# A change to a kernel

A Trainium2 kernel in Tile. Each change is traced through the code before it is run; then its result is given, and at the end why.

## The inputs

From the reference program:

~~~python
D_MODEL = 1024
BATCH = 1
SEQ = 512
DEPTH = 1
D_MIX = D_MODEL
D_ATTN = D_MIX // 2
D_LRU = D_MIX - D_ATTN
HEAD_DIM = 64
V_DIM = 2 * HEAD_DIM
N_ATTN_HEADS = D_ATTN // V_DIM
N_LRU_BLOCKS = 8
LRU_BLOCK = D_LRU // N_LRU_BLOCKS
CONV_WIDTH = 4
CONV_PAD = (CONV_WIDTH // 2, CONV_WIDTH - 1 - CONV_WIDTH // 2)
LRU_C = 8.0
MIX_IN = 3 * D_ATTN + 2 * D_LRU
D_FF = ((8 * D_MODEL // 3 + 127) // 128) * 128
ROPE_THETA = 10000.0
Q_BLOCK = 128
EPS = 1e-6
N_SUB = 3
_first_inputs = first_inputs
_narrow_inputs = first_inputs
DEPTH_2 = 2
GRID_W = 64
CTX_LEN = 256
N_Q_HEADS = 8
N_KV_HEADS = 2
Q_PER_KV = N_Q_HEADS // N_KV_HEADS
ATTN_WIDTH = N_Q_HEADS * HEAD_DIM
KV_WIDTH = N_KV_HEADS * HEAD_DIM
POOL_WINDOWS = (2, 4, 8, 16)
POOL_GROUP = 128
POOL_WIDTH = POOL_GROUP * len(POOL_WINDOWS)
SG_GROUPS = 4
SG_GROUP_WIDTH = 128
SG_CHUNK = 128
SG_WIDTH = SG_GROUPS * SG_GROUP_WIDTH
CONV_WIDTH_2 = 512
CONV_K = 3
EVEN_IN = ATTN_WIDTH + 2 * KV_WIDTH + POOL_WIDTH
TOP_K = 2
def setup_inputs(seed=0):
    out = dict(first_inputs(seed))
    for name, value in second_inputs(seed + 1).items():
        if name != "x":
            out[name + "_2"] = value
    return out
def setup_inputs(seed=0):
    import zlib
    import numpy as np
    out = dict(_drawn_inputs(seed))
    spreads = {}
    factors = {'ctx_2': 5.707,
     'q_gain_2': 8.0,
     'k_gain_2': 8.0,
     'sg_gain_2': 4.797,
     'router_g_b_2': 23.122,
     'router_e_b_2': 24.818,
     'sg_b_2': 3.463}
    for name, (base, spread) in spreads.items():
        noise = np.random.default_rng([zlib.crc32(name.encode()), seed]).standard_normal(out[name].shape)
        drawn = base * np.exp(spread * noise) if base else spread * noise
        out[name] = __import__('jax').numpy.asarray(drawn.astype(out[name].dtype))
    for name, factor in factors.items():
        out[name] = (out[name] * factor).astype(out[name].dtype)
    return out
~~~

## The kernel

This version passes the check below. Parts that the changes do not touch are left out, as marked.

~~~python
from contextlib import ExitStack
import numpy as np
import concourse.bass as bass
import concourse.tile as tile
from concourse import mybir
F32 = mybir.dt.float32
F32R = mybir.dt.float32r
BF16 = mybir.dt.bfloat16
FP16 = mybir.dt.float16
I32 = mybir.dt.int32
AF = mybir.ActivationFunctionType
OP = mybir.AluOpType
AX = mybir.AxisListType
PSUM = bass.MemoryType.PSUM
ET = mybir.EngineType
P = 128
D = 1024
S = 512
KD = D // P
EPS = 1e-6
DFF = 2816
NF = DFF // P
FF_PARTS = (7, 6, 6, 3)
NE = 16
NX = 3
NBLK = 23
NROW = 2 * S
NOROW = 2048.0
NWROW = NE * 6 * P
LAMBDA_INIT = 0.8 - 0.6 * float(np.exp(-0.3 * 0))
VEC = {}
_o = 0
for _n, _w in (
    ("b_ada", 72), ("norm_g", 48), ("mod_b", 96), ("n1g", 16), ("n2g", 16), ("conv_w", 16), ("conv_b", 4),
    ("lru_b", 16), ("lru_lam", 8), ("subln", 1), ("q_gain", 1), ("k_gain", 1), ("pool_scale", 4),
    ("conv2_w", 12), ("rbias", 2), ("invf", 1),
):
    VEC[_n] = (_o, _w)
    _o += _w
NVEC = _o
MAT = {n: i for i, n in enumerate(("ident", "perm1", "perm2", "bd64", "ones1024", "ones128"))}
MC = {}
_o = 0
for _n, _w in (("iota", 128), ("prio", 4), ("one16", 16), ("tok", 8), ("wrow", 6)):
    MC[_n] = _o
    _o += _w
NMC = _o
def halves():
    return (slice(0, 256), slice(256, 512))
class Prog:
    def __init__(self, tc, A, ctx, nk4=27, nhf=5, nraw=3, nw=10, nmv=3):
        self.tc, self.nc, self.A = tc, tc.nc, A
        self.n = 0
        self.cp = ctx.enter_context(tc.tile_pool(name="cp", bufs=1))
        self.k4p = ctx.enter_context(tc.tile_pool(name="k4", bufs=nk4))
        self.rawp = ctx.enter_context(tc.tile_pool(name="raw", bufs=nraw))
        self.wp = ctx.enter_context(tc.tile_pool(name="w", bufs=nw))
        self.mvp = ctx.enter_context(tc.tile_pool(name="mv", bufs=nmv))
        self.hfp = ctx.enter_context(tc.tile_pool(name="hf", bufs=nhf))
        self.smp = ctx.enter_context(tc.tile_pool(name="sm", bufs=2))
        self.psp = ctx.enter_context(tc.tile_pool(name="ps", bufs=1, space=PSUM))
        self.dr = ctx.enter_context(tc.tile_pool(name="dr", bufs=1, space=bass.MemoryType.DRAM))
        self.bgq = []
        self.fixed = None
    def nm(self, s):
        self.n += 1
        return f"{s}_{self.n}"
    def k4(self, dt=F32, s="k4"):
        if self.fixed is not None:
            n = self.roles[s] = self.roles.get(s, -1) + 1
            if (s, n) not in self.fixed:
                self.fixed[s, n] = self.k4p.tile([P, 1024], dt, name=self.nm(s), tag="k4")
            return self.fixed[s, n]
        return self.k4p.tile([P, 1024], dt, name=self.nm(s), tag="k4")
    def raw(self):
        return self.rawp.tile([P, 1024], F32, name=self.nm("raw"), tag="raw")
    def w(self):
        return self.wp.tile([P, 1024], F32R, name=self.nm("w"), tag="w")
    def aux(self, dt=F32, s="aux"):
        return self.mvp.tile([P, 1024], dt, name=self.nm(s), tag="mv")
    def hf(self, dt=F32, s="hf"):
        return self.hfp.tile([P, 256], dt, name=self.nm(s), tag="hf")
    def sq(self):
        return self.hfp.tile([P, 256], F32, name=self.nm("sq"), tag="sq", bufs=3)
    def acc(self):
        return self.hfp.tile([P, 256], F32, name=self.nm("acc"), tag="acc", bufs=2)
    def pg(self, dt=F32, s="pg"):
        return self.hfp.tile([P, 512], dt, name=self.nm(s), tag="pg", bufs=5)
    def sm(self, w, dt=F32, tag=None, bufs=2, p=P):
        return self.smp.tile([p, w], dt, name=self.nm("sm"), tag=tag or f"s{w}", bufs=bufs)
    def cst(self, w, dt=F32, s="c"):
        n = self.nm(s)
        return self.cp.tile([P, w], dt, name=n, tag=n)
    def psa(self, dt=F32):
        return self.psp.tile([P, 512], dt, name=self.nm("pa"), tag="pa", bufs=3)
    def pst(self):
        return self.psp.tile([P, 512], F32, name=self.nm("pt"), tag="pt", bufs=1)
    def psb(self, dt=F32):
        return self.psp.tile([P, 1024], dt, name=self.nm("pb"), tag="pb", bufs=2)
    def vec(self, name, i=0, n=1):
        o = VEC[name][0] + i
        return self.vecs[:, o:o + n]
    def mat(self, name):
        i = MAT[name]
        return self.mats[:, i * P:(i + 1) * P]
    def soon(self, n=400):
        return self.tc.high_priority(offset=n)
    def hilo(self, src, hi, lo):
        self.nc.scalar.copy(hi, src)
        self.nc.vector.tensor_sub(lo, src, hi.bitcast(F32))
    def mm3(self, p, wh, wl, xh, xl, start, stop):
        mm = self.nc.tensor.matmul
        mm(p, wh, xh, start=start, stop=False)
        mm(p, wh, xl, start=False, stop=False)
        mm(p, wl, xh, start=False, stop=stop)
    def wload(self, src, a, w, where="ww"):
        raw = self.raw()
        hi, lo = ({"w": self.w, "k": lambda: self.k4(F32R, "wk"), "a": lambda: self.aux(F32R)}[c]() for c in where)
        n = a * w
        dst = raw[:, :n]
        if a > 1:
            dst = dst.rearrange("p (a w) -> p a w", a=a)
        self.nc.sync.dma_start(dst, src)
        self.hilo(raw[:, :n], hi[:, :n], lo[:, :n])
        return hi, lo
    def wchunk(self, arr, i, where="ww"):
        return self.wload(arr[i], 1, arr.shape[-1], where)
    def setup(self):
        nc, A = self.nc, self.A
        self.x = []
        xt = [self.k4(F32, "x") for _ in range(4)]
        srep = self.k4(F32, "srep")
        nc.sync.dma_start(srep, A["c_rep"][0])
        self.s1 = srep
        nc.scalar.activation(srep, srep, AF.Silu)
        self.vecs = self.cst(NVEC)
        nc.sync.dma_start(self.vecs, A["vecs"])
        self.mats = self.cst(len(MAT) * P)
        nc.sync.dma_start(self.mats, A["mats"])
        for i in range(4):
            nc.sync.dma_start(xt[i], A["xT"][i])
        self.set_x(xt)
        self.xs = self.dr.tile([4, P, 1024], F32, name="xs", tag="xs")
        self.eps = self.cst(1)
        nc.vector.memset(self.eps, EPS)
    def set_x(self, tiles):
        self.xt = tiles
        self.x = [t[:, j * 512:(j + 1) * 512] for t in tiles for j in range(2)]
    def spill_x(self):
        for i, t in enumerate(self.xt):
            self.nc.sync.dma_start(self.xs[i], t)
        self.xt = self.x = None
    def load_x(self):
        tiles = [self.k4(F32, "x") for _ in range(4)]
        for i, t in enumerate(tiles):
            self.nc.sync.dma_start(t, self.xs[i])
        self.set_x(tiles)
    def mv_group(self, arr, g, outs, now=False):
        def step(m):
            def go():
                if now:
                    w = self.k4(F32, "mv")
                else:
                    w = self.aux()
                self.nc.sync.dma_start(w, arr[g * 8 + m])
                for i, (s, dst) in enumerate(outs):
                    last = i == len(outs) - 1
                    junk = w if last else self.k4(F32, "junk")
                    self.nc.vector.scalar_tensor_tensor(
                        junk, w, 1.0, s, op0=OP.mult, op1=OP.mult, accum_out=dst[:, m:m + 1])
# ... lines 171 to 176 left out
    def bg(self, n):
        for _ in range(min(n, len(self.bgq))):
            self.bgq.pop(0)()
    def bg_flush(self):
        self.bg(len(self.bgq))
    def queue(self, fn):
        self.bgq.append(fn)
    def gvec(self, s="gv"):
        return self.cst(8, F32, s)
    def rstd_into(self, out, t, m, ps, n):
        nc = self.nc
        nc.scalar.activation(out, ps, AF.Abs_reciprocal_sqrt, bias=self.eps[:, 0:1], scale=1.0)
        nc.vector.tensor_scalar(m, ps, EPS, -0.5, op0=OP.add, op1=OP.mult)
        nc.vector.tensor_mul(t, out, out)
        nc.vector.tensor_mul(t, t, m)
        nc.vector.scalar_tensor_tensor(out, t, 1.5, out, op0=OP.add, op1=OP.mult)
    def rstd_half(self, acc):
        p = self.pst()
        self.nc.tensor.matmul(p[:, :256], self.mat("ones1024"), acc, start=True, stop=True)
        r, t, m = self.hf(), self.hf(), self.hf()
        self.rstd_into(r, t, m, p[:, :256], 256)
        return r
    def sq_add(self, src, acc, first):
        nc = self.nc
        if first:
            nc.scalar.square(acc, src)
        else:
            s = self.sq()
            nc.scalar.square(s, src)
            nc.gpsimd.tensor_add(acc, acc, s)
    def prenorm(self, hs, acc, G, sh, h, x=None):
        nc = self.nc
        x = x or self.x
        r = self.rstd_half(acc)
        for k in range(KD):
            t = self.hf()
            nc.vector.tensor_mul(t, x[k][:, hs], r)
            if isinstance(h[k], tuple):
                hi, lo = h[k]
                nc.scalar.activation(t, t, AF.Identity, bias=sh[:, k:k + 1], scale=G[:, k:k + 1])
                self.hilo(t, hi[:, hs], lo[:, hs])
            else:
                nc.vector.tensor_scalar(h[k][:, hs], t, G[:, k:k + 1], sh[:, k:k + 1], op0=OP.mult, op1=OP.add)
    def postnorm(self, hs, acc, y, Gp):
        nc = self.nc
        r = self.rstd_half(acc)
        acc2 = self.acc()
        for m in range(KD):
            t = self.hf()
            nc.vector.tensor_mul(t, y[m][:, hs], r)
            xm = self.x[m][:, hs]
            nc.vector.scalar_tensor_tensor(xm, t, Gp[:, m:m + 1], xm, op0=OP.mult, op1=OP.add)
            self.sq_add(xm, acc2, m == 0)
        return acc2
    def alloc_split(self, n=KD):
        out = []
        for i in range(0, n, 2):
            a, b = self.k4(F32R, "hh"), self.k4(F32R, "hl")
            for j in range(2):
                if i + j < n:
                    out.append((a[:, j * 512:(j + 1) * 512], b[:, j * 512:(j + 1) * 512]))
        return out
    def alloc_f32(self, n=KD):
        out = []
        for i in range(0, n, 2):
            a = self.k4(F32, "pg")
            out += [a[:, 0:512], a[:, 512:1024]][:n - i]
        return out
    def ffn(self, h, win, wout, boundary, split=2, bg=0):
# ... lines 246 to 248 left out
        for part, nf in enumerate(FF_PARTS):
# ... lines 250 to 252 left out
            def gate_up(pair, at, cols, n):
# ... lines 254 to 261 left out
                with self.soon():
                    sv = self.pg()[:, :n]
                    nc.scalar.activation(sv, pg[:, :n], AF.Silu)
                    nc.vector.tensor_mul(sv, sv, pu[:, :n])
                    self.hilo(sv, ah, al)
            last = part == len(FF_PARTS) - 1
            first = fs if last else fs[:split] if part == 0 else []
            pairs = []
            if last:
                self.bg_flush()
            for i, f in enumerate(first):
                pairs.append((self.wchunk(win, 2 * f), self.wchunk(win, 2 * f + 1, "kk" if i > 1 else "ww")))
            act = [self.k4(F32R, "act") for f in first]
            if last:
                dn = [self.wchunk(wout[part], i, "ka") for i in range(nf)]
                for hs in halves():
                    for pr, at in zip(pairs, act):
                        gate_up(pr, at, hs, 256)
                    acc = self.acc()
# ... lines 281 to 292 left out
                continue
            for hs in halves() if first else ():
                for pr, at in zip(pairs, act):
                    gate_up(pr, at, hs, 256)
            self.bg(bg * len(first))
            for f in fs[len(first):]:
                at = self.k4(F32R, "act")
                act.append(at)
                gate_up((self.wchunk(win, 2 * f), self.wchunk(win, 2 * f + 1)), at, slice(0, 512), 512)
                self.bg(bg)
            if y is None:
                y = self.alloc_f32()
            for m in range(KD):
# ... lines 306 to 310 left out
                if part == 0:
                    nc.scalar.copy(y[m], py)
                else:
                    nc.vector.tensor_add(y[m], y[m], py)
    def proj_steps(self, p, w, h, cols=slice(0, 512)):
        wh, wl = w
        for k in range(KD):
            ks = slice(k * P, (k + 1) * P)
            self.mm3(p, wh[:, ks], wl[:, ks], h[k][0][:, cols], h[k][1][:, cols], k == 0, k == KD - 1)
            if k % 2 == 1:
                yield 1.3
    def proj(self, *a):
        for _ in self.proj_steps(*a):
            pass
    @staticmethod
    def weave(*streams):
        live = [[0.0, t, g] for g, t in streams]
        while live:
            s = min(live, key=lambda v: v[0] / v[1])
            try:
                s[0] += next(s[2])
            except StopIteration:
                live.remove(s)
    def halfwise(self, items, h, hs):
        for w, evac in items:
            p = self.psa()[:, :256]
            self.proj(p, w, h, hs)
            with self.soon():
                evac(hs, p)
    def tok_half(self, wt, h, hs):
        pp = self.psb()
        out = []
        for b in range(2):
            bs = slice(hs.start + b * P, hs.start + (b + 1) * P)
            p = pp[:, b * 512:b * 512 + 512]
            for k in range(KD):
                wh, wl = wt[k // 2]
                ws = slice((k % 2) * 512, (k % 2) * 512 + 512)
                self.mm3(p, h[k][0][:, bs], h[k][1][:, bs], wh[:, ws], wl[:, ws], k == 0, k == KD - 1)
            out.append(p)
        return out
    def out_proj(self, srcs, arr, evac, done):
        mix = self.alloc_split()
        for k in range(KD):
            self.hilo(srcs[k], mix[k][0], mix[k][1])
        self.load_x()
        wt = [self.wchunk(arr, m, "kk" if m > 4 else "ww") for m in range(KD)]
        for hs in halves():
            acc = self.acc()
            for m in range(KD):
                py = self.psa()[:, :256]
                self.proj(py, wt[m], mix, hs)
                evac(m, hs, py, acc)
            done(hs, acc, mix)
    def rope_tables(self):
        nc = self.nc
        cs = self.k4(F32, "cs")
        pos = self.k4(I32, "pos")
        nc.sync.dma_start(pos[:, :512], self.A["pos"])
        w = self.k4(F32, "ang")
        ang, kk = w[:, :512], w[:, 512:]
# ... lines 372 to 390 left out
        return cs
    def rope(self, src, perm, cos, sin, hi, lo):
        nc = self.nc
        n = src.shape[-1]
        pp = self.psa()[:, :n]
        nc.tensor.matmul(pp, self.mat(perm), src, start=True, stop=True)
        t, u = self.pg()[:, :n], self.pg()[:, :n]
        nc.gpsimd.tensor_mul(t, src, cos)
        nc.vector.tensor_mul(u, pp, sin)
        nc.vector.tensor_add(t, t, u)
        self.hilo(t, hi, lo)
# ... lines 402 to 437 left out
    def lru_chunk(self, c, A, wg, h, arr, iy, rec):
        nc = self.nc
        if A is None:
            A = self.k4(F32, "xc")
# ... lines 442 to 449 left out
        B = self.k4(F32R, "xcs")
        xh, xl = B[:, :512], B[:, 512:]
        self.hilo(xc, xh, xl)
        T = []
# ... lines 454 to 482 left out
        py = self.psa()
# ... lines 484 to 489 left out
        nc.vector.scalar_tensor_tensor(g, g, 1.0, py, op0=OP.add, op1=OP.mult)
# ... lines 491 to 507 left out
        wt = [(self.k4(F32R, "wth"), self.k4(F32R, "wtl")) for _ in range(1)]
# ... lines 509 to 527 left out
        def flip(n, pe):
            pt = self.psa()
            for c in range(4):
                nc.tensor.transpose(pt[:, c * P:(c + 1) * P], pe[:, c * P:(c + 1) * P], self.mat("ident"))
            dst = [t.rearrange("p (c q) -> p c q", c=4)[:, :, (n % 2) * P:(n % 2 + 1) * P] for t in wt[-1]]
            self.hilo(pt.rearrange("p (c q) -> p c q", c=4), dst[0], dst[1])
        def values(half):
            for c in range(4):
                e = slice(hd * P, hd * P + P)
                el = slice(512 + e.start, 512 + e.stop)
                ks = slice(c * 256, c * 256 + 256)
                self.mm3(po[:, half * 256:half * 256 + 256], v[c][:, e], v[c][:, el], wt[-1][0][:, ks], wt[-1][1][:, ks], c == 0, c == 3)
# ... lines 540 to 561 left out
    def mixer1(self, h, cs, evac, done):
        nc, A = self.nc, self.A
        arr = A["mix_in"]
        X = [self.k4(F32, "xc") for _ in range(2)]
# ... lines 566 to 581 left out
        wg = self.wchunk(A["lru_g"], 0)
# ... lines 583 to 588 left out
            def others():
                nonlocal wg, rec
                c = i + 1
                if c < 4:
                    yield from self.diff_qk(c, arr, h, cs, qk[c])
                    if c == 2:
                        wg = self.wchunk(A["lru_g"], 1)
                        rec += self.alloc_f32(2)
                    yield from self.lru_chunk(c, X[c] if c < 2 else None, wg, h, arr, 4 + c, rec[c])
            self.weave((self.diff_head(i, *qk[i], v, att[i]), 11.0), (others(), 25.0))
        self.out_proj(att + rec, A["mix_out"], evac, done)
    def head_norm(self, ps, gain, n):
        nc = self.nc
        sq = self.pg()[:, :n]
        nc.scalar.square(sq, ps)
        pm = self.psa()[:, :n]
        nc.tensor.matmul(pm, self.mat("bd64"), sq, start=True, stop=True)
        r, t = self.pg()[:, :n], self.pg()[:, :n]
        self.rstd_into(r, t, sq, pm, n)
        nc.vector.scalar_tensor_tensor(t, ps, gain, r, op0=OP.mult, op1=OP.mult)
        return t
    def even_mixer(self, h, get_hc, evac, done):
        nc, A = self.nc, self.A
        arr = A["even_in"]
# ... lines 613 to 628 left out
        def put_v(s, n, blk):
            pt = self.psa()[:, :n]
            for b in range(n // P):
                nc.tensor.transpose(pt[:, b * P:(b + 1) * P], s[:, b * P:(b + 1) * P], self.mat("ident"))
            o = slice(blk * P, blk * P + n)
            self.hilo(pt, vh[:, o], vl[:, o])
# ... lines 635 to 649 left out
        def project_q(c):
            if c < 2:
                p = sq[c]
            else:
                p = self.psa()
                yield from self.proj_steps(p, self.wchunk(arr, 2 + c), h)
            q = self.k4(F32R, "q")
            self.rope(self.head_norm(p, self.vec("q_gain"), 512), "perm2", cos, sin, q[:, :512], q[:, 512:])
            qs.append(q)
            yield 1.7
# ... lines 660 to 665 left out
            def heads():
                yield from self.gqa_head(qs[c], slice(0, 64), kv, outs[c])
                yield from self.gqa_head(qs[c], slice(64, 128), kv, outs[c])
            def others():
                if c < 3:
                    yield from project_q(c + 1)
                yield from self.pool_chunk(c, arr, h, pw, edge, pools[c])
            self.weave((heads(), 21.0), (others(), 12.8 if c < 3 else 6.0))
        self.out_proj(outs + pools, A["even_out"], evac, done)
    def gqa_head(self, q, r, kv, out):
# ... lines 676 to 679 left out
        wt = []
        def scores(n):
# ... lines 682 to 684 left out
            for ks in (slice(0, 512), slice(512, 768)):
                self.mm3(sc[:, ks], q[r, qs], q[r, ql], kh[r, ks], kl[r, ks], True, True)
            mx, l = self.sm(1, tag="mx2", bufs=3), self.sm(1, tag="l2", bufs=3)
            nc.vector.tensor_reduce(mx, sc[:, :768], axis=AX.X, op=OP.max)
# ... lines 689 to 694 left out
        def flip(n, pe):
            th, tl, tx = wt[-1]
            pt, pc = self.psa(), self.psa()
            for b in range(6):
                dst = pt[:, b * P:(b + 1) * P] if b < 4 else pc[:, (b - 4) * P:(b - 3) * P]
                nc.tensor.transpose(dst, pe[:, b * P:(b + 1) * P], self.mat("ident"))
            js = slice((n % 2) * P, (n % 2 + 1) * P)
            self.hilo(v3(pt, 4), v3(th, 4)[:, :, js], v3(tl, 4)[:, :, js])
            tx4 = v3(tx, 4)
            self.hilo(v3(pc[:, :256], 2), tx4[:, 0:2, js], tx4[:, 2:4, js])
        def values(half):
            th, tl, tx = wt[-1]
            for b in range(6):
                vs = slice(b * P, (b + 1) * P)
                if b < 4:
                    mh, ml = th[:, b * 256:(b + 1) * 256], tl[:, b * 256:(b + 1) * 256]
                else:
                    mh, ml = tx[:, (b - 4) * 256:(b - 3) * 256], tx[:, (b - 2) * 256:(b - 1) * 256]
                self.mm3(po[:, half * 256:half * 256 + 256], vh[:, vs], vl[:, vs], mh, ml, b == 0, b == 5)
        pe = scores(0)
        yield 1.0
        for n in range(1, 5):
            ne = scores(n) if n < 4 else None
            yield 1.0
            if n % 2 == 1:
                wt.append(tuple(self.k4(F32R, "pt") for _ in range(3)))
            flip(n - 1, pe)
            yield 0.7
# ... lines 723 to 725 left out
            pe = ne
        nc.scalar.copy(out[r, :], po[r, :])
    def pool_chunk(self, g, arr, h, pw, edge, out):
        nc = self.nc
# ... lines 730 to 732 left out
        X = self.k4(F32, "px")
        T = [self.k4(F32, "py") for _ in range(min(g + 1, 2))]
        nc.gpsimd.memset(X[:, 0:8], 0.0)
        nc.gpsimd.memset(X[:, 520:528], 0.0)
        nc.scalar.copy(X[:, 8:520], p)
        src, lo, hi = X, 0, 528
        for lvl in range(g + 1):
            a, b = (1, 0) if lvl == 0 else (1 << (lvl - 1), 1 << (lvl - 1))
            lo, hi = lo + a, hi - b
            dst = T[lvl % 2]
            nc.gpsimd.tensor_add(dst[:, lo:hi], src[:, lo - a:hi - a], src[:, lo + b:hi + b])
            src = dst
        w2 = win // 2
        nc.gpsimd.tensor_mul(src[:, 8:8 + w2], src[:, 8:8 + w2], edge[:, g * 16:g * 16 + w2])
        nc.gpsimd.tensor_mul(src[:, 520 - w2:520], src[:, 520 - w2:520], edge[:, g * 16 + 16 - w2:g * 16 + 16])
        d = self.pg()
        nc.vector.scalar_tensor_tensor(d, src[:, 8:520], 1.0 / win, X[:, 8:520], op0=OP.mult, op1=OP.subtract)
        t = self.k4(F32R, "pd")
        self.hilo(d, t[:, :512], t[:, 512:])
        py = self.psa()
        ws = slice(g * P, (g + 1) * P)
        self.mm3(py, pw[0][:, ws], pw[1][:, ws], t[:, :512], t[:, 512:], True, True)
        nc.vector.tensor_scalar(out, py, self.vec("pool_scale", g), None, op0=OP.mult)
        yield 0.7
    def odd_mixer(self, h, evac, done):
        nc, A = self.nc, self.A
        arr = A["odd_in"]
        yc, yd = self.alloc_f32(4), self.alloc_f32(4)
        sgc = self.k4(F32, "sgc")
        nc.sync.dma_start(sgc, A["sg_rep"])
        sgb, sgg = sgc[:, :512], sgc[:, 512:]
        z0 = [self.pg() for _ in range(2)]
        put = lambda z: lambda hs, p: nc.scalar.copy(z[:, hs], p)
        mul = lambda z: lambda hs, p: nc.vector.tensor_mul(z[:, hs], p, z[:, hs])
        items = [(self.wchunk(arr, 3 * c + i, "ww" if c == 0 or i == 0 else "kk"), f(z0[c])) for c in range(2) for i, f in enumerate((put, mul))]
        b0 = self.pg()
# ... lines 769 to 772 left out
        for c in range(4):
            if c < 2:
                z = z0[c]
            else:
                z = self.pg()
                p = self.psa()
                self.proj(p, self.wchunk(arr, 3 * c), h)
                nc.scalar.copy(z, p)
                p = self.psa()
                self.proj(p, self.wchunk(arr, 3 * c + 1), h)
                nc.vector.tensor_mul(z, p, z)
            zc = self.pg()
            w = lambda j: self.vec("conv2_w", 4 * j + c)
            nc.vector.tensor_scalar(zc, z, w(1), None, op0=OP.mult)
            nc.vector.scalar_tensor_tensor(zc[:, 1:512], z[:, 0:511], w(0), zc[:, 1:512], op0=OP.mult, op1=OP.add)
# ... lines 788 to 796 left out
        for p in self.tok_half(wv, h, slice(0, 256)) + self.tok_half(wv, h, slice(256, 512)):
# ... lines 798 to 808 left out
            t = self.k4(F32R, "vn")
            self.hilo(v, t[:, :512], t[:, 512:])
            vn.append(t)
        sw = self.wchunk(A["sg_w"], 0)
        for g in range(4):
# ... lines 814 to 816 left out
            for n in range(4):
                self.mm3(ps[:, n * P:(n + 1) * P], vn[n][:, gs], vn[n][:, gl], sw[0][:, gs], sw[1][:, gs], True, True)
            s = self.pg()
            nc.vector.tensor_add(s.rearrange("p (n q) -> p n q", n=4), ps.rearrange("p (n q) -> p n q", n=4),
# ... lines 821 to 823 left out
            nc.vector.tensor_mul(yc[g], pu, s)
        self.out_proj(yc + yd, A["odd_out"], evac, done)
    def moe_consts(self):
        nc, A = self.nc, self.A
        t = self.k4(F32, "mc")
        nc.sync.dma_start(t[:, :NMC + 2 * P], A["moe_c"])
        self.mc = self.cst(NMC, F32, "mc")
        nc.vector.tensor_copy(self.mc, t[:, :NMC])
# ... lines 832 to 834 left out
        for l in range(2):
            t = self.cst(160, F32, "rw")
            nc.sync.dma_start(t, A["router_w"][l])
            self.rw.append(t)
        self.ytab = self.dr.tile([NROW, D], F32, name="ytab", tag="ytab")
    def mcv(self, name, n):
        o = MC[name]
        return self.mc[:, o:o + n]
    def router_half(self, l, hs, h, L):
        nc = self.nc
        p = self.psa()
        for k in range(KD):
            nc.tensor.matmul(p[:20, :256], self.rw[l][:, k * 20:(k + 1) * 20], h[k][:, hs], start=k == 0, stop=k == KD - 1)
        nc.vector.tensor_scalar(L[:, hs], p[:20, :256], self.vec("rbias", l)[:20], None, op0=OP.add)
    def table_half(self, i, h, tab):
        nc = self.nc
        for b in (2 * i, 2 * i + 1):
            bs = slice(b * P, (b + 1) * P)
            pt = self.psb()
            for k in range(KD):
                nc.tensor.transpose(pt[:, k * P:(k + 1) * P], h[k][:, bs], self.mat("ident"))
            t = self.k4(F32, "ht")
            nc.scalar.copy(t[:, :512], pt[:, :512])
            nc.vector.tensor_copy(t[:, 512:], pt[:, 512:])
            nc.sync.dma_start(tab[bs, :], t)
    def route(self, L):
        nc = self.nc
        V = nc.vector
        tt = V.tensor_tensor
        sm = lambda w, s, dt=F32: self.sm(w, dt, tag="r_" + s, bufs=1)
        pt = self.psa()
        for b in range(4):
# ... lines 867 to 870 left out
        gl = lg3[:, :, 0:4]
        r4 = lambda t: t.rearrange("p (b e) -> p b e", b=4)
        u4 = lambda t: t.unsqueeze(2)
        bc = lambda t: t.unsqueeze(2).to_broadcast((P, 4, 4))
        prio = self.mcv("prio", 4).unsqueeze(1).to_broadcast((P, 4, 4))
        def first_max(x, m, oh, tmp):
            V.tensor_reduce(u4(m), x, axis=AX.X, op=OP.max)
            tt(r4(oh), x, bc(m), OP.is_ge)
            tt(r4(oh), r4(oh), prio, OP.mult)
            V.tensor_reduce(u4(tmp), r4(oh), axis=AX.X, op=OP.max)
            tt(r4(oh), r4(oh), bc(tmp), OP.is_equal)
# ... lines 882 to 902 left out
        W = sm(8, "W" + str(self.layer))
# ... lines 904 to 909 left out
        E = sm(128, "E")
# ... lines 911 to 940 left out
        for dst, src in ((E8, self.mcv("iota", 16)), (X8, xb)):
            tt(t3, e3, src.unsqueeze(1).to_broadcast((P, 8, 16)), OP.mult)
            V.tensor_reduce(dst.unsqueeze(2), t3, axis=AX.X, op=OP.add)
        q, m8, blk, pm = sm(8, "q"), sm(8, "m8"), sm(8, "blk"), sm(8, "pm")
        V.tensor_scalar(m8, P8, 128.0, None, op0=OP.is_ge)
        V.scalar_tensor_tensor(q, P8, 256.0, m8, op0=OP.is_ge, op1=OP.add)
        V.scalar_tensor_tensor(q, P8, 384.0, q, op0=OP.is_ge, op1=OP.add)
        V.scalar_tensor_tensor(pm, q, -128.0, P8, op0=OP.mult, op1=OP.add)
        tt(blk, X8, q, OP.add)
        tt(blk, blk, E8, OP.subtract)
        tt(blk, blk, m8, OP.mult)
        tt(blk, blk, E8, OP.add)
        pi = self.psa()
        for j in range(8):
            a = self.smp.tile([P, P], FP16, name=self.nm("oa"), tag="oa", bufs=3)
            bm = self.smp.tile([P, 24], FP16, name=self.nm("ob"), tag="ob", bufs=3)
            V.tensor_scalar(a, self.mcv("iota", P), pm[:, j:j + 1], None, op0=OP.is_equal)
            V.tensor_scalar(bm, self.mcv("iota", 24), blk[:, j:j + 1], self.mcv("tok", 8)[:, j:j + 1],
                            op0=OP.is_equal, op1=OP.mult)
            nc.tensor.matmul(pi[:, :24], a, bm, start=j == 0, stop=j == 7)
        rows, low = sm(24, "rows"), sm(24, "low")
        V.tensor_scalar(rows, pi[:, :24], NOROW, None, op0=OP.add)
        oidx = sm(24, "oidx" + str(self.layer), I32)
        V.tensor_copy(oidx, rows)
        V.tensor_scalar(low, rows, float(S), float(-S), op0=OP.is_ge, op1=OP.mult)
        idx = sm(24, "idx" + str(self.layer), I32)
        tt(idx, rows, low, OP.add)
        x7 = sm(7 * 16, "x7")
        x73 = x7.rearrange("p (j e) -> p j e", j=7)
        tt(x73, inc.unsqueeze(1).to_broadcast((P, 7, 16)), self.mcv("iota", 7).unsqueeze(2).to_broadcast((P, 7, 16)), OP.is_le)
        eid = sm(8, "eid")
        V.tensor_reduce(eid[:, 0:7].unsqueeze(2), x73, axis=AX.X, op=OP.add)
        wr = sm(42, "wr" + str(self.layer), I32)
        for j in range(7):
            V.scalar_tensor_tensor(wr[:, 6 * j:6 * j + 6], eid[:, j:j + 1].to_broadcast((P, 6)), float(6 * P),
                                   self.mcv("wrow", 6), op0=OP.mult, op1=OP.add)
        nx = sm(1, "nx" + str(self.layer), I32)
        V.tensor_copy(nx, inc[:, 15:16])
        return W, oidx, idx, wr, nx
    def gather(self, out, table, idx, last):
        self.nc.gpsimd.indirect_dma_start(out=out, out_offset=None, in_=table, in_offset=bass.IndirectOffsetOnAxis(ap=idx, axis=0),
                                          bounds_check=last, oob_is_err=False)
    def moe_weights(self, l, e, tiles):
        wg = self.A[f"moe_w{l}"]
        out = []
        for i in tiles:
            raw = self.raw()
            hi, lo = (self.w(), self.w()) if i % 3 == 0 else (self.k4(F32R, "mwh"), self.k4(F32R, "mwl"))
            if isinstance(e, int):
                self.nc.sync.dma_start(raw, wg[(e * 6 + i) * P:(e * 6 + i + 1) * P, :])
            else:
                self.gather(raw, wg, e[:, i:i + 1], NWROW - 1)
            self.hilo(raw, hi, lo)
            out.append((hi, lo))
        return out
    def block_x(self, st):
        nc = self.nc
        xg = self.aux()
        self.gather(xg, st["tab"], st["idx"][:, st["blk"]:st["blk"] + 1], S - 1)
        pt = self.psb()
        for k in range(KD):
            ks = slice(k * P, (k + 1) * P)
            nc.tensor.transpose(pt[:, ks], xg[:, ks], self.mat("ident"))
        st["x"] = xh, xl = self.k4(F32R, "xh"), self.k4(F32R, "xl")
        self.hilo(pt, xh, xl)
    def block_in(self, st):
        nc = self.nc
        xh, xl = st["x"]
        wt = self.moe_weights(st["l"], st["e"], range(4))
        pg = self.psa()
        for k in range(KD):
            ks = slice(k * P, (k + 1) * P)
            wh, wl = wt[k // 2]
            ws = slice((k % 2) * 512, (k % 2) * 512 + 512)
            self.mm3(pg, xh[:, ks], xl[:, ks], wh[:, ws], wl[:, ws], k == 0, k == KD - 1)
        st["s"] = s = self.hf()
        nc.scalar.activation(s, pg[:, :256], AF.Silu)
        nc.vector.tensor_mul(s, s, pg[:, 256:512])
    def block_out(self, st):
        nc = self.nc
        s, blk = st["s"], st["blk"]
        wt = self.moe_weights(st["l"], st["e"], (4, 5))
        pa = self.psa()
        for c in range(2):
            cs = slice(c * P, (c + 1) * P)
            nc.tensor.transpose(pa[:, cs], s[:, cs], self.mat("ident"))
        ah, al = self.hf(F32R, "ah"), self.hf(F32R, "al")
        self.hilo(pa[:, :256], ah, al)
        py = self.psb()
        for n in range(2):
            ns = slice(n * 512, n * 512 + 512)
            for c in range(2):
                cs = slice(c * P, (c + 1) * P)
                wh, wl = wt[c]
                self.mm3(py[:, ns], ah[:, cs], al[:, cs], wh[:, ns], wl[:, ns], c == 0, c == 1)
        y = self.k4(F32, "ye")
        nc.scalar.copy(y[:, :512], py[:, :512])
        nc.vector.tensor_copy(y[:, 512:], py[:, 512:])
        nc.gpsimd.indirect_dma_start(out=self.ytab, out_offset=bass.IndirectOffsetOnAxis(ap=st["oidx"][:, blk:blk + 1], axis=0),
                                     in_=y, in_offset=None, bounds_check=NROW - 1, oob_is_err=False)
    def blocks(self, sts):
        for i in range(len(sts) + 2):
            if i < len(sts):
                self.block_x(sts[i])
            if 0 <= i - 1 < len(sts):
                self.block_in(sts[i - 1])
            if 0 <= i - 2:
                self.block_out(sts[i - 2])
    def moe(self, l, routed, tab, g2, done):
        nc = self.nc
        W, oidx, idx, wr, nx = routed
        ytab = self.ytab
        block = lambda j, e: {"l": l, "blk": j, "e": e, "idx": idx, "oidx": oidx, "tab": tab}
        dyn = lambda j: wr[:, 6 * j:6 * j + 6]
        nx = nc.values_load(nx[0:1, 0:1], min_val=0, max_val=7)
        self.blocks([block(e, e) for e in range(NE)] + [block(NE + j, dyn(j)) for j in range(NX)])
        self.tc.no_sync_barrier()
        with self.tc.If(nx > NX):
            self.fixed = {}
            for j in range(NX, 7):
                self.roles = {}
                self.blocks([block(NE + j, dyn(j))])
            self.fixed = None
        self.tc.no_sync_barrier()
        for i, hs in enumerate(halves()):
            acc = self.acc()
            for b in (2 * i, 2 * i + 1):
                bs = slice(b * P, (b + 1) * P)
                ys = []
                for c in range(2):
                    t = self.k4(F32, "yc")
                    j = c * 4 + b
                    nc.sync.dma_start(t, ytab[j * P:(j + 1) * P, :])
                    ys.append(t)
                nc.vector.tensor_scalar(ys[0], ys[0], W[:, b:b + 1], None, op0=OP.mult)
                nc.vector.scalar_tensor_tensor(ys[0], ys[1], W[:, 4 + b:5 + b], ys[0], op0=OP.mult, op1=OP.add)
                pt = self.psb()
                for k in range(KD):
                    ks = slice(k * P, (k + 1) * P)
                    nc.tensor.transpose(pt[:, ks], ys[0][:, ks], self.mat("ident"))
                for k in range(KD):
                    xk = self.x[k][:, bs]
                    nc.vector.scalar_tensor_tensor(xk, pt[:, k * P:(k + 1) * P], g2[:, k:k + 1], xk, op0=OP.mult, op1=OP.add)
            if done is not None:
                for k in range(KD):
                    self.sq_add(self.x[k][:, hs], acc, k == 0)
                done(hs, acc)
def program(tc, A, stop=None):
    nc = tc.nc
    with ExitStack() as ctx:
        K = Prog(tc, A, ctx)
        K.setup()
        def finish():
            for k in range(KD):
                nc.sync.dma_start(A["out"][k], K.x[k])
        ada = [K.gvec("ada") for _ in range(9)]
        for g in (1, 0):
            K.mv_group(A["w_ada"], g, [(K.s1, ada[g])], now=True)
        sh1, G1, Gp1 = ([K.gvec("ad") for _ in range(3)] for _ in range(3))
        def pre_vecs(j):
            nc.vector.tensor_add(sh1[j], ada[3 * j], K.vec("b_ada", 24 * j, 8))
            nc.vector.tensor_add(G1[j], ada[3 * j + 1], K.vec("b_ada", 24 * j + 8, 8))
            nc.vector.scalar_tensor_tensor(G1[j], G1[j], 1.0, K.vec("norm_g", 16 * j, 8), op0=OP.add, op1=OP.mult)
        def post_vecs(j, w):
            nc.vector.tensor_add(Gp1[j], ada[3 * j + 2], K.vec("b_ada", 24 * j + 16, 8))
            nc.vector.scalar_tensor_tensor(Gp1[j], Gp1[j], w, K.vec("norm_g", 16 * j + 8, 8), op0=OP.mult, op1=OP.mult)
        pre_vecs(0)
        K.mv_group(A["w_ada"], 2, [(K.s1, ada[2])])
        K.queue(lambda: post_vecs(0, 0.5))
        for j in (1, 2):
            for g in (1, 0):
                K.mv_group(A["w_ada"], 3 * j + g, [(K.s1, ada[3 * j + g])])
            K.queue(lambda j=j: pre_vecs(j))
            K.mv_group(A["w_ada"], 3 * j + 2, [(K.s1, ada[3 * j + 2])])
            K.queue(lambda j=j: post_vecs(j, 1.0 if j == 1 else 0.5))
        def first_h(src, hv, hs_list, G, sh):
            for hs in hs_list:
                acc = K.acc()
                for k in range(KD):
                    K.sq_add(src[k][:, hs], acc, k == 0)
                K.prenorm(hs, acc, G, sh, hv, src)
        h = K.alloc_split()
        first_h(K.x, h, halves(), G1[0], sh1[0])
        class To:
            def __init__(self, G, sh, h=None, split=True, extra=None):
                self.h, self.G, self.sh, self.split, self.extra = h, G, sh, split, extra
            def __call__(self, hs, acc):
                if self.h is None:
                    self.h = K.alloc_split() if self.split else K.alloc_f32()
                K.prenorm(hs, acc, self.G, self.sh, self.h)
                if self.extra:
                    self.extra(hs, self.h)
        def post_boundary(j, nxt):
            def go(hs, acc, y):
                acc2 = K.postnorm(hs, acc, y, Gp1[j])
                if nxt is not None:
                    nxt(hs, acc2)
            return go
        ffw = lambda n: (A[n + "_in"], [A[f"{n}_out{i}"] for i in range(len(FF_PARTS))])
        to = To(G1[1], sh1[1], h)
        cs = [None]
        def pre_mixer1():
            cs[0] = K.rope_tables()
            K.softplus4()
            K.diff_lambda()
# ... lines 1146 to 1150 left out
        y1 = K.alloc_f32
        st = {}
        def evac1(m, hs, py, acc):
            if "y" not in st:
                st["y"] = K.alloc_f32()
            nc.scalar.copy(st["y"][m][:, hs], py)
            K.sq_add(py, acc, m == 0)
        to2 = To(G1[2], sh1[2])
        pb = post_boundary(1, to2 if stop != "mix1" else None)
        def done1(hs, acc, mix):
            to2.h = mix
            pb(hs, acc, st["y"])
        K.mixer1(to.h, cs[0], evac1, done1)
        if stop == "mix1":
            return finish()
        s2, s3 = K.k4(F32, "s2"), K.k4(F32, "s3")
        for t, i in ((s2, 1), (s3, 2)):
            nc.sync.dma_start(t, A["c_rep"][i])
            nc.scalar.activation(t, t, AF.Silu)
        mod = [[K.gvec("mod") for _ in range(6)] for _ in range(2)]
# ... lines 1171 to 1173 left out
        def mod_vecs(l, i):
            for g in range(3 * i, 3 * i + 3):
                nc.vector.tensor_add(mod[l][g], mod[l][g], K.vec("mod_b", 48 * l + 8 * g, 8))
            gn = K.vec(("n1g", "n2g")[i], 8 * l, 8)
            nc.vector.scalar_tensor_tensor(G2[l][i], mod[l][3 * i + 1], 1.0, gn, op0=OP.add, op1=OP.mult)
        def ctx_vecs():
            for g in range(2):
                nc.vector.tensor_add(cmod[g], cmod[g], K.vec("mod_b", 8 * g, 8))
            nc.vector.scalar_tensor_tensor(Gc, cmod[1], 1.0, K.vec("n1g", 0, 8), op0=OP.add, op1=OP.mult)
        for l in range(2):
            for g in range(6):
# ... lines 1185 to 1190 left out
                if g % 3 == 2:
                    K.queue(lambda l=l, i=g // 3: mod_vecs(l, i))
        if stop == "ffn2":
            K.bgq = []
            to3 = None
        else:
            to3 = To(G2[0][0], mod[0][0], to2.h)
        K.queue(K.moe_consts)
        K.ffn(to2.h, *ffw("ffn2"), post_boundary(2, to3), bg=5)
        K.bg_flush()
        if stop == "ffn2":
            return finish()
        h = to3.h
        for l in range(2):
            K.layer = l
            g1, g2 = mod[l][2], mod[l][5]
            def evac2(m, hs, py, acc):
                xm = K.x[m][:, hs]
                nc.vector.scalar_tensor_tensor(xm, py, g1[:, m:m + 1], xm, op0=OP.mult, op1=OP.add)
                K.sq_add(xm, acc, m == 0)
            tab = K.dr.tile([S, D], F32, name=f"tab{l}", tag=f"tab{l}")
            L = K.hfp.tile([20, S], F32, name=f"L{l}", tag="pg", bufs=5)
            def routing(hs, hv):
                K.router_half(l, hs, hv, L)
                K.table_half(hs.start // 256, hv, tab)
            to_moe = To(G2[l][1], mod[l][3], split=False, extra=routing)
            if l == 0:
                def get_hc():
                    ct = [K.k4(F32, "ctx") for _ in range(2)]
                    xc, hc = [], []
                    cp = [(K.k4(F32R, "hch"), K.k4(F32R, "hcl")) for _ in range(2)]
                    for i in range(2):
                        nc.sync.dma_start(ct[i], A["ctxT"][i])
                        for j in range(4):
                            js = slice(j * 256, (j + 1) * 256)
                            xc.append(ct[i][:, js])
                            hc.append((cp[i][0][:, js], cp[i][1][:, js]))
                    first_h(xc, hc, (slice(0, 256),), Gc, cmod[0])
                    return hc
                K.even_mixer(h, get_hc, evac2, (lambda hs, acc, mix: to_moe(hs, acc)) if stop != "mixL0" else (lambda hs, acc, mix: None))
            else:
                K.odd_mixer(h, evac2, (lambda hs, acc, mix: to_moe(hs, acc)) if stop != "mixL1" else (lambda hs, acc, mix: None))
            if stop == f"mixL{l}":
                return finish()
            routed = K.route(L)
            to_next = To(G2[1][0], mod[1][0]) if l == 0 and stop != "moe0" else None
            K.moe(l, routed, tab, g2, to_next)
            if stop == f"moe{l}":
                return finish()
            if l == 0:
                h = to_next.h
        finish()
def _fm(w):
    k, n = w.shape
    return np.ascontiguousarray(w.reshape(k // P, P, n // P, P).transpose(2, 1, 0, 3).reshape(n // P, P, k))
def _tok(w):
    return w.reshape(4, 2, P, 512).transpose(0, 2, 1, 3).reshape(4, P, 1024)
def _cols(v):
    return np.asarray(v).reshape(-1, P).T
def _ffn_layout(w_in, w_out, pre, out):
    g = _fm(w_in[:, :DFF])
    u = _fm(w_in[:, DFF:])
    out[pre + "_in"] = np.stack([g, u], 1).reshape(2 * NF, P, D)
    f0 = 0
    for i, n in enumerate(FF_PARTS):
        o = _fm(w_out[f0 * P:(f0 + n) * P])
        if i == len(FF_PARTS) - 1:
            o = o.transpose(1, 0, 2).reshape(P, n, 1024).transpose(1, 0, 2)
        out[f"{pre}_out{i}"] = o
        f0 += n
def constants():
    m = {n: np.zeros((P, P), np.float32) for n in MAT}
    i = np.arange(P)
    m["ident"][i, i] = 1.0
    for p in range(P):
        d = p % 64
        if d < 32:
            m["perm1"][p + 32, p] = -1.0
        else:
            m["perm1"][p - 32, p] = 1.0
        d = p % 32
        if d < 16:
            m["perm2"][p + 16, p] = -1.0
        else:
            m["perm2"][p - 16, p] = 1.0
    m["bd64"][:64, :64] = 1.0 / 64
    m["bd64"][64:, 64:] = 1.0 / 64
    m["ones1024"][:] = 1.0 / 1024
    m["ones128"][:] = 1.0 / 128
# ... lines 1280 to 1304 left out
def layout(i):
# ... lines 1306 to 1312 left out
    def put(name, a):
        o, w = VEC[name]
        v[:, o:o + w] = a
# ... lines 1316 to 1325 left out
    put("q_gain", np.tile(i["q_gain_2"].reshape(64, 1), (2, 1)))
    put("k_gain", np.tile(i["k_gain_2"].reshape(64, 1), (2, 1)))
# ... lines 1328 to 1369 left out
    out["router_w"] = rw.reshape(2, KD, P, 20).transpose(0, 2, 1, 3).reshape(2, P, 160)
    gu = np.concatenate([i["w_gate_2"], i["w_up_2"]], 3).reshape(2, NE, 4, 2, P, 512).transpose(0, 1, 2, 4, 3, 5)
    dn = i["w_down_2"].reshape(2, NE, 2, P, D)
    mw = np.concatenate([gu.reshape(2, NE, 4, P, 1024), dn], 2).reshape(2, NWROW, 1024)
    out["moe_w0"], out["moe_w1"] = mw
    return {k: np.ascontiguousarray(a) for k, a in out.items()}
OUT_SHAPE = (KD, P, S)
def kernel(**inputs):
    import concourse.bacc as bacc
    from concourse.bass_utils import run_bass_kernel_spmd as run
    arrays = layout(inputs)
    nc = bacc.Bacc("TRN2", target_bir_lowering=False, num_devices=1)
    A, ins = {}, {}
    for name, a in arrays.items():
        ins["in_" + name] = a
        A[name] = nc.dram_tensor("in_" + name, a.shape, mybir.dt.from_np(a.dtype), kind="ExternalInput").ap()
    A["out"] = nc.dram_tensor("out", OUT_SHAPE, F32, kind="ExternalOutput").ap()
    with tile.TileContext(nc) as tc:
        program(tc, A)
    r = run(nc, [ins], core_ids=[0])
# ... lines 1390 to 1392 left out
~~~

## The check

Each version is built for the chip and then run in the instruction-level simulator with its race detector on. The run must end, and the outputs must be finite and agree with the reference within bounds. A version can fail by a data race, a semaphore race, a deadlock, NaN or inf, wrong values, a read of memory that it has not written, or a refusal by the build. The simulator fills memory that was never written with NaN and refuses most reads of bytes that still belong to an earlier tile. Tile gives a tile its slot at its first write; tiles of one tag take their slots in the order in which the code first writes them, while other ready work may be reordered; a deadlock over slots is found when the kernel is built.

## Change 1, to the kernel above

~~~diff
--- before.py
+++ after.py
@@ -48,7 +48,7 @@
 def halves():
     return (slice(0, 256), slice(256, 512))
 class Prog:
-    def __init__(self, tc, A, ctx, nk4=27, nhf=5, nraw=3, nw=10, nmv=3):
+    def __init__(self, tc, A, ctx, nk4=24, nhf=5, nraw=6, nw=10, nmv=3):
         self.tc, self.nc, self.A = tc, tc.nc, A
         self.n = 0
         self.cp = ctx.enter_context(tc.tile_pool(name="cp", bufs=1))
@@ -66,16 +66,18 @@
         self.n += 1
         return f"{s}_{self.n}"
     def k4(self, dt=F32, s="k4"):
-        if self.fixed is not None:
-            n = self.roles[s] = self.roles.get(s, -1) + 1
-            if (s, n) not in self.fixed:
-                self.fixed[s, n] = self.k4p.tile([P, 1024], dt, name=self.nm(s), tag="k4")
-            return self.fixed[s, n]
-        return self.k4p.tile([P, 1024], dt, name=self.nm(s), tag="k4")
+        return self.role(s, lambda: self.k4p.tile([P, 1024], dt, name=self.nm(s), tag="k4"))
+    def role(self, s, make):
+        if self.fixed is None:
+            return make()
+        n = self.roles[s] = self.roles.get(s, -1) + 1
+        if (s, n) not in self.fixed:
+            self.fixed[s, n] = make()
+        return self.fixed[s, n]
     def raw(self):
         return self.rawp.tile([P, 1024], F32, name=self.nm("raw"), tag="raw")
-    def w(self):
-        return self.wp.tile([P, 1024], F32R, name=self.nm("w"), tag="w")
+    def w(self, dt=F32R):
+        return self.role("w", lambda: self.wp.tile([P, 1024], dt, name=self.nm("w"), tag="w"))
     def aux(self, dt=F32, s="aux"):
         return self.mvp.tile([P, 1024], dt, name=self.nm(s), tag="mv")
     def hf(self, dt=F32, s="hf"):
@@ -980,19 +982,28 @@
     def gather(self, out, table, idx, last):
         self.nc.gpsimd.indirect_dma_start(out=out, out_offset=None, in_=table, in_offset=bass.IndirectOffsetOnAxis(ap=idx, axis=0),
                                           bounds_check=last, oob_is_err=False)
-    def moe_weights(self, l, e, tiles):
-        wg = self.A[f"moe_w{l}"]
+    def moe_weights(self, st, tiles, new, pool=False):
+        nc = self.nc
+        wg, e = self.A[f"moe_w{st['l']}"], st["e"]
         out = []
         for i in tiles:
-            raw = self.raw()
-            hi, lo = (self.w(), self.w()) if i % 3 == 0 else (self.k4(F32R, "mwh"), self.k4(F32R, "mwl"))
+            raw, hi, lo = self.raw(), new(F32R), new(F32R)
             if isinstance(e, int):
-                self.nc.sync.dma_start(raw, wg[(e * 6 + i) * P:(e * 6 + i + 1) * P, :])
+                nc.sync.dma_start(raw, wg[(e * 6 + i) * P:(e * 6 + i + 1) * P, :])
             else:
                 self.gather(raw, wg, e[:, i:i + 1], NWROW - 1)
-            self.hilo(raw, hi, lo)
+            if pool:
+                nc.scalar.copy(hi, raw)
+                nc.gpsimd.tensor_sub(lo, raw, hi.bitcast(F32))
+            else:
+                self.hilo(raw, hi, lo)
             out.append((hi, lo))
         return out
+    def block_win(self, st, pool=False):
+        if "wi" not in st:
+            st["wi"] = self.moe_weights(st, range(4), self.k4, pool)
+    def block_wout(self, st):
+        st["wo"] = self.moe_weights(st, (4, 5), self.w)
     def block_x(self, st):
         nc = self.nc
         xg = self.aux()
@@ -1001,12 +1012,12 @@
         for k in range(KD):
             ks = slice(k * P, (k + 1) * P)
             nc.tensor.transpose(pt[:, ks], xg[:, ks], self.mat("ident"))
-        st["x"] = xh, xl = self.k4(F32R, "xh"), self.k4(F32R, "xl")
+        st["x"] = xh, xl = self.w(), self.w()
         self.hilo(pt, xh, xl)
     def block_in(self, st):
         nc = self.nc
         xh, xl = st["x"]
-        wt = self.moe_weights(st["l"], st["e"], range(4))
+        wt = st["wi"]
         pg = self.psa()
         for k in range(KD):
             ks = slice(k * P, (k + 1) * P)
@@ -1019,7 +1030,7 @@
     def block_out(self, st):
         nc = self.nc
         s, blk = st["s"], st["blk"]
-        wt = self.moe_weights(st["l"], st["e"], (4, 5))
+        wt = st["wo"]
         pa = self.psa()
         for c in range(2):
             cs = slice(c * P, (c + 1) * P)
@@ -1033,27 +1044,33 @@
                 cs = slice(c * P, (c + 1) * P)
                 wh, wl = wt[c]
                 self.mm3(py[:, ns], ah[:, cs], al[:, cs], wh[:, ns], wl[:, ns], c == 0, c == 1)
-        y = self.k4(F32, "ye")
+        y = self.w(F32)
         nc.scalar.copy(y[:, :512], py[:, :512])
         nc.vector.tensor_copy(y[:, 512:], py[:, 512:])
         nc.gpsimd.indirect_dma_start(out=self.ytab, out_offset=bass.IndirectOffsetOnAxis(ap=st["oidx"][:, blk:blk + 1], axis=0),
                                      in_=y, in_offset=None, bounds_check=NROW - 1, oob_is_err=False)
     def blocks(self, sts):
-        for i in range(len(sts) + 2):
-            if i < len(sts):
-                self.block_x(sts[i])
-            if 0 <= i - 1 < len(sts):
-                self.block_in(sts[i - 1])
-            if 0 <= i - 2:
-                self.block_out(sts[i - 2])
-    def moe(self, l, routed, tab, g2, done):
+        n = len(sts)
+        for i in range(-1, n + 1):
+            if i + 1 < n:
+                self.block_win(sts[i + 1])
+                self.block_x(sts[i + 1])
+            if 0 <= i < n:
+                self.block_in(sts[i])
+                self.block_wout(sts[i])
+            if i >= 1:
+                self.block_out(sts[i - 1])
+    def moe(self, l, first, routed, tab, g2, done):
         nc = self.nc
         W, oidx, idx, wr, nx = routed
         ytab = self.ytab
         block = lambda j, e: {"l": l, "blk": j, "e": e, "idx": idx, "oidx": oidx, "tab": tab}
         dyn = lambda j: wr[:, 6 * j:6 * j + 6]
         nx = nc.values_load(nx[0:1, 0:1], min_val=0, max_val=7)
-        self.blocks([block(e, e) for e in range(NE)] + [block(NE + j, dyn(j)) for j in range(NX)])
+        sts = [block(e, e) for e in range(NE)] + [block(NE + j, dyn(j)) for j in range(NX)]
+        for st, pre in zip(sts, first):
+            st.update(pre)
+        self.blocks(sts)
         self.tc.no_sync_barrier()
         with self.tc.If(nx > NX):
             self.fixed = {}
@@ -1232,9 +1249,12 @@
                 K.odd_mixer(h, evac2, (lambda hs, acc, mix: to_moe(hs, acc)) if stop != "mixL1" else (lambda hs, acc, mix: None))
             if stop == f"mixL{l}":
                 return finish()
+            first = [{"l": l, "e": e} for e in range(2)]
+            for st in first:
+                K.block_win(st, pool=True)
             routed = K.route(L)
             to_next = To(G2[1][0], mod[1][0]) if l == 0 and stop != "moe0" else None
-            K.moe(l, routed, tab, g2, to_next)
+            K.moe(l, first, routed, tab, g2, to_next)
             if stop == f"moe{l}":
                 return finish()
             if l == 0:
~~~

### Trace

1. Diff in order.
 - Constructor: `nk4` 27→24, `nraw` 3→6; tags k4 and raw.
 - `k4` goes through `role`; `w` gains a dtype and also goes through `role`.
 - `moe_weights` takes `st`, `new`, `pool`; with `pool` the low part is made by `nc.gpsimd.tensor_sub`.
 - New `block_win` (8 k4 tiles, key "wi") and `block_wout` (4 w tiles, key "wo").
 - `block_x` results and the output tile `y` move from k4 to w.
 - `blocks` is reordered; `moe` merges `first`.
 - `program` prefetches two experts before `route`.

2. Space. 27+3 tiles of 4 KiB become 24+6, so the bytes are equal. Every k4 user outside the MoE loses three slots, and that needs counting.

3. New Pool operand. `raw`, `hi.bitcast(F32)` and `lo` are all SBUF, and the Trainium skill's PSUM page forbids Pool only PSUM operands. `hi` is written by `nc.scalar.copy(hi, raw)` just before; both accesses are of tracked tiles, so Tile orders them. The fp32 subtraction is elementwise with matching [128,1024] shapes. Nothing wrong here.

4. Names. `first` holds `l`, `e`, and "wi" after `block_win`. `st.update(pre)` writes the same `l` and e=0,1, adds "wi", and `if "wi" not in st` skips a second load. `block_in` reads "wi" and `block_out` reads "wo". For n=19:
 - i=-1: x0.
 - i=0: x1, in0, wo0.
 - i=1: win2, x2, in1, wo1, out0.
 - i=9: win10, x10, in9, wo9, out8.
 - i=18: in18, wo18, out17.
 - i=19: out18.
 Every "wo" and "s" exists before its `block_out`.

5. MoE k4 count. x holds 4 and the two prefetched experts 16, so 20. At i=1, win2 wants 8 more, total 28. Does it block? wi0 ends with `block_in(0)`, whose x tiles are in tag w and come earlier. It then holds 20 of 24. Closed.

6. Tag w, 10 slots. Order: x0 (2), x1 (2), wo0 (4), x2 (2), wo1 (4), y0. After in0 and in1, x2+wo0+wo1 is 10, and y0 wants an eleventh. The matmuls of `block_out(0)` write `py`, not `y`, so wo0 drains first and y0 gets its slot. `psb` has two buffers and `py` waits only for that slot. Steady state holds.

7. The `If`. With one block per call the w roles are 0,1 (x), 2 to 5 (wo), 6 (y, F32), the same dtype per index each j. Seven of 10 w slots and 8 k4 roles plus x fit. Reuse between j is ordered by tile dependencies. `raw` has 6 buffers, consumed by `hilo` at once.

8. k4 in `ffn`, part 0, second FFN: x 4, h 8 (`alloc_split`), s2 and s3 2, act 7 make 21. `y = self.alloc_f32()` adds 4, total 25. Is the 25th tile a deadlock? Its first write is the evacuation of m=6. The m=7 matmuls go to another of three `psa` buffers and need no y slot, so act is released afterwards, provided omitted lines 306-310 are as their use suggests. This over-demand dissolves.

9. k4 in `ffn`, last part, nf=3. `bg_flush` runs first. Then x 4, h 8, y 4 = 16; the pair for i=2 uses "kk": 2, so 18; `dn` uses "ka": 3 k4, so 21; act 3, so 24. `gate_up` for act2 needs h and the kk pair in both halves, and `dn`, y and x are needed afterwards. Exactly 24 of 24 in code order, with zero margin; before there were three spare.

10. Does anything else sit in k4 then? srep: all `mv_group` steps have been flushed, so it is free. `pre_mixer1` is defined before the first FFN as a callable that stores `cs[0] = K.rope_tables()`, and `rope_tables` returns a k4 tile that `mixer1` reads later. Its call is in omitted lines 1146-1150. As a deferred closure beside `K.queue(K.moe_consts)` it has the shape of a queued background job. If it is queued, cs is written before `pairs`, and the count is 25: act2 has to wait for a slot. dn waits for act, h serves both halves, x and y wait for the boundary. None of these can be released without act2. Unless the kk pair frees a slot first, that would be a slot cycle, found at build. If it is called after the FFN, the count stays 24. The call itself is unseen.

11. `out_proj` after mixer 1: mix 8, x 4, kk for m=5,6,7 6, y 4 = 22. After the even mixer: mix 8, x 4, kk 6, `to_moe` h 4 = 22, plus an `ht` tile 23. Both fit.

12. Mixer 1 itself: h 8, cs 1, v 4 (hi/lo per token block), att 2, rec 2 = 17. To this come two heads' q/k tiles, `wth`/`wtl` 2, and the woven `lru_chunk`'s xc, xcs and the list T. With about two tiles per head's q/k this reaches 21, then 23 with wt, and xc, xcs and T push it to 25 or more. `diff_qk`, `diff_head` and part of `lru_chunk` are omitted, so the total cannot be formed exactly. Some tiles can drain, yet the code's thrift (rec grown only at c==2, X made for two chunks only) indicates pressure near the former 27.

13. Even mixer: h 8, cos/sin 1, kh/kl 2, vh/vl 2, q 2, outs 2, pools 2 = 19 as an upper figure, then three `pt` tiles and perhaps two score tiles, so 24; `px` and `py` come late in the weave by the yield weights. It is close, with omitted allocations.

14. Weighing. The MoE rewrite is sound: names, roles, w slots and the Pool subtraction close. The risk is `nk4=24`. The last FFN part counts 24 of 24 without the rope table, which its deferred definition makes likely to be live, and the woven mixer 1 looks larger than 24. Either could give a slot cycle at build, before any value is computed. No race or wrong value was found. The forecast is a slot deadlock, tempered by the unseen lines.

Verdict before the run: it deadlocks (chance of passing: 42 in 100).

### Result

The version passed the check.

## Why change 1 passed

A near version deadlocked:

~~~text
DeadlockException: Deadlock detected!
Tile w_889_5100 (needed by I-5103, InstTensorTensor from kernel.py::110) is waiting for a slot of tag 'w' of pool 'w' (bufs=9); all of that tag's slots are held by w_876_5075, w_877_5076, w_879_5081, w_880_5082, w_882_5087, w_883_5088, w_885_5093, w_886_5094, w_888_5099.
Tile aux_1048_6084 (needed by I-6085, InstDMACopy from kernel.py::165) is waiting for a slot of tag 'mv' of pool 'mv' (bufs=3); all of that tag's slots are held by aux_1042_6069, aux_1044_6074, aux_1046_6079.
[cut]
~~~

From that version to this one (the hunks that bear on the fault; 8 others are left out):

~~~diff
--- before.py
+++ after.py
@@ -49,5 +49,5 @@
     return (slice(0, 256), slice(256, 512))
 class Prog:
-    def __init__(self, tc, A, ctx, nk4=27, nhf=5, nraw=4, nw=9, nmv=3):
+    def __init__(self, tc, A, ctx, nk4=24, nhf=5, nraw=6, nw=10, nmv=3):
         self.tc, self.nc, self.A = tc, tc.nc, A
         self.n = 0
~~~

The tightest printed place that the near run bears on is `out_proj`. `wt = [self.wchunk(arr, m, "kk" if m > 4 else "ww") for m in range(KD)]` takes two `w` tiles for each of m=0..4, ten in all. `for hs in halves()` uses every pair in both halves, and here none is released before the last is written. The constructor's `nw=10` is exactly that.

The near version had `nw=9`. Its message shows nine held tiles, four pairs from `w_876_5075`, `w_877_5076` to `w_885_5093`, `w_886_5094` and then `w_888_5099` alone, and `w_889_5100` waiting: the fifth load's low part, in the subtraction of `hilo`. The spacing of three fits one raw and two w tiles per `wload`. The message names no caller; the first mixer's `out_proj` is likely, since the waiting `mv` tiles come later under `mv_group`. That wait is probably downstream.

Both splits total 40 tiles (27+4+9 and 24+6+10), so space does not separate them. The deciding rule, slots freed only after the last use, comes from the message and the code. The last `ffn` part also loads five "ww" chunks, ten tiles; the message does not show it stuck.

The new MoE use of `w` peaks at eleven requests, but `wo0` is finished before `y0` is first written. That `nk4=24` suffices is shown by the pass.

On a chip. No chip run of this version is shown, and a pass in the simulator leaves that open.

The trace in hindsight. Steps 10 and 12 went wrong. Step 10 took up the case that `pre_mixer1` is queued and made 25 k4 tiles of it, but did not show that the kk pair stays held until act2 is written; its readers, the `gate_up` matmuls, do not need act2. Step 12 put "25 or more" on mixer 1 while saying that the total cannot be formed, and took the code's thrift as evidence. A slot deadlock needs tiles that are held with no possible release: step 10 did not show that for all its holders, and step 12 listed none. Step 14 turned both into the forecast.

No step visited the `w` demand outside the MoE. Step 11 counted only the six "kk" tiles of `out_proj` (22 and 23 k4 tiles, correct) and skipped the ten "ww" tiles beside them. Step 9 likewise counted k4 only. Printed code gives exactly ten against `nw=10`.

The MoE counts in steps 5 and 6 hold: 20 k4 tiles before `win2`, and the eleventh `w` request satisfied once `wo0` drains. The passing version has no slot cycle of the kind forecast.

To carry over. When slots are moved between pools, count for each tag the tiles that one loop keeps alive across both halves, here ten `w` tiles in `out_proj`. Call an excess a deadlock only after showing that no holder can finish without the waiting tile.
